# A change to a kernel

A Trainium2 kernel in raw Bass. Each change is traced through the code before it is run; then its result is given, and at the end why.

## The inputs

From the reference program:

~~~python
D_MODEL = 1024
BATCH = 1
SEQ = 512
DEPTH = 2
HEAD_DIM = 64
A_HEADS = 6
A_PATTERNS = ((128, 1), (512, 4), (2048, 16))
B_HEADS = 6
C_Q_HEADS = 6
C_KV_HEADS = 2
C_GROUP = C_Q_HEADS // C_KV_HEADS
C_WINDOW = 128
N_BRANCHES = 3
A_WIDTH = A_HEADS * HEAD_DIM
B_WIDTH = B_HEADS * HEAD_DIM
C_Q_WIDTH = C_Q_HEADS * HEAD_DIM
C_KV_WIDTH = C_KV_HEADS * HEAD_DIM
IN_SIZES = (A_WIDTH, A_WIDTH, A_WIDTH, B_WIDTH, B_WIDTH, B_WIDTH, B_HEADS,
            C_Q_WIDTH, C_KV_WIDTH, C_KV_WIDTH, N_BRANCHES * D_MODEL)
IN_COLS = sum(IN_SIZES)
BLOCK = 128
ROPE_THETA = 10000.0
RMS_EPS = 1e-6
NEG_INF = -1e30
PEER_HEADS = 8
PEER_DK = 256
PEER_DK_HALF = PEER_DK // 2
N_KEYS = 128
N_EXPERTS = N_KEYS * N_KEYS
PEER_TOPK = 16
PEER_CHUNK = 128
kernel_name = "hybrid_dilated_fox_swasink_peer"
_drawn_inputs = setup_inputs
def setup_inputs(seed: int = 0) -> dict:
    key = jax.random.key(seed)
    ks = jax.random.split(key, 18)
    f32 = jnp.float32
    def nrm(k, shape, scale):
        return jax.random.normal(k, shape, f32) * scale
    return {
        "x": nrm(ks[0], (BATCH, SEQ, D_MODEL), 1.0),
        "positions": jnp.broadcast_to(jnp.arange(SEQ, dtype=jnp.int32), (BATCH, SEQ)),
        "norm1_g": 1.0 + nrm(ks[1], (DEPTH, D_MODEL), 0.05),
        "w_in": nrm(ks[2], (DEPTH, D_MODEL, IN_COLS), D_MODEL ** -0.5),
        "b_forget": 2.0 + nrm(ks[3], (DEPTH, B_HEADS), 0.5),
        "sinks": nrm(ks[4], (DEPTH, C_Q_HEADS), 0.5),
        "b_gate": nrm(ks[5], (DEPTH, N_BRANCHES, D_MODEL), 0.1),
        "w_br_a": nrm(ks[6], (DEPTH, A_WIDTH, D_MODEL), A_WIDTH ** -0.5),
        "w_br_b": nrm(ks[7], (DEPTH, B_WIDTH, D_MODEL), B_WIDTH ** -0.5),
        "w_br_c": nrm(ks[8], (DEPTH, C_Q_WIDTH, D_MODEL), C_Q_WIDTH ** -0.5),
        "w_out": nrm(ks[9], (DEPTH, D_MODEL, D_MODEL), D_MODEL ** -0.5),
        "norm2_g": 1.0 + nrm(ks[10], (DEPTH, D_MODEL), 0.05),
        "peer_wq": nrm(ks[11], (DEPTH, D_MODEL, PEER_HEADS * PEER_DK), D_MODEL ** -0.5),
        "peer_k1": nrm(ks[12], (DEPTH, N_KEYS, PEER_DK_HALF), PEER_DK_HALF ** -0.5),
        "peer_k2": nrm(ks[13], (DEPTH, N_KEYS, PEER_DK_HALF), PEER_DK_HALF ** -0.5),
        "peer_u": nrm(ks[14], (DEPTH, N_EXPERTS, D_MODEL), D_MODEL ** -0.5),
        "peer_v": nrm(ks[15], (DEPTH, N_EXPERTS, D_MODEL), PEER_HEADS ** -0.5),
        "final_g": 1.0 + nrm(ks[16], (D_MODEL,), 0.05),
    }
def setup_inputs(seed=0):
    import zlib
    import numpy as np
    out = dict(_drawn_inputs(seed))
    spreads = {}
    factors = {'sinks': 5.131}
    for name, (base, spread) in spreads.items():
        noise = np.random.default_rng([zlib.crc32(name.encode()), seed]).standard_normal(out[name].shape)
        drawn = base * np.exp(spread * noise) if base else spread * noise
        out[name] = __import__('jax').numpy.asarray(drawn.astype(out[name].dtype))
    for name, factor in factors.items():
        out[name] = (out[name] * factor).astype(out[name].dtype)
    return out
~~~

## The kernel

This version passes the check below. Parts that the changes do not touch are left out, as marked.

~~~python
from contextlib import ExitStack
import numpy as np
import concourse.bass as bass
from concourse import mybir
ALU = mybir.AluOpType
ACT = mybir.ActivationFunctionType
F32 = mybir.dt.float32
F32R = mybir.dt.float32r
I32 = mybir.dt.int32
U32 = mybir.dt.uint32
AX = mybir.AxisListType
P = 128
T, D = 512, 1024
NT, NK = T // P, D // P
DH = 64
HEADS = 6
HP = HEADS // 2
TOPK = 16
PH = 8
RMS_EPS = 1e-6
SCALE = DH ** -0.5
MASKED = -1e30 / SCALE
CW = 2048
KV_CHUNKS, KV_COLS = 2, 4 * DH
KVW = NK // 2 * KV_COLS
PROJ_CHUNKS, PROJ_PARTS, PROJ_COLS = 4, 2, 454
F_COL, QA_COL, VA_COL = 0, 2 * HEADS, 2 * HEADS + 5 * P
OUT_PARTS = 2
EARLY, EARLY_CHUNKS = 4, 2
C_ATT, C_MRG, C_OUT, C_WQ, C_U, C_V = KV_CHUNKS + HP * PROJ_CHUNKS, NK * 3, 4, PH, 64, 64
# ... lines 31 to 33 left out
P_U = P_WQ + C_WQ // 2
P_V = P_U + C_U // 2
PAIRS = P_V + C_V // 2
# ... lines 37 to 39 left out
HB, F_BANK = (0, 1, 2, 4, 5, 6), 3
# ... lines 41 to 46 left out
TURN_BANK, O_BANK, GATE_BANK = 2, 3, 4
OUT_BANK = (2, 3, 0, 1), (4, 5, 6, 7)
PRE_SLOTS = 2
SLOTS = PRE_SLOTS + 2 * NW
FILLED = SLOTS - 1
PROJ_GROUPS = PROJ_CHUNKS * NT * NK // 2
EARLY_GROUPS, EARLY_FIRST, EARLY_LAST = EARLY * NK, 3, 5
SPLIT_HI_AT, SPLIT_LO_AT = {0: 0, 3: 1, 6: 2, 9: 3}, {1: 0, 4: 1, 7: 2, 10: 3}
LAST_HI_AT, LAST_LO_AT = {0: 0, 7: 1}, {1: 0, 8: 1}
# ... lines 56 to 64 stand in the diff
TD = NDT * P
ROWED = NT - 1
E = 32
TU = TD - E
# ... lines 69 to 99 stand in the diff
PI_BELOW = float(np.nextafter(np.float32(np.pi), np.float32(0)))
def wait_alone(eng, sem, value, passed):
    eng.wait_ge(sem, value)
    eng.sem_inc(passed, 1)
class Count:
    def __init__(self, sem):
        self.sem, self.n = sem, 0
# ... lines 107 to 110 left out
class Chain:
    def __init__(self, eng, sem, before, per, passed=None):
        self.eng, self.sem, self.before, self.per, self.n = eng, sem, before, per, 0
        self.passed = passed
    def __call__(self, ins):
        self.n += 1
        ins.then_inc(self.sem, 1)
        if self.passed:
            wait_alone(self.eng, self.sem, self.before + self.n, self.passed)
        else:
            self.eng.wait_ge(self.sem, self.before + self.n)
    def end(self):
        assert self.n == self.per, (self.n, self.per)
# ... lines 124 to 128 left out
def early_groups(i):
    if i <= PRE_SLOTS:
        return EARLY_FIRST * i
    spread = EARLY_GROUPS - EARLY_FIRST * PRE_SLOTS - EARLY_LAST
    return EARLY_GROUPS if i > SLOTS else EARLY_FIRST * PRE_SLOTS + spread * (i - PRE_SLOTS) // (SLOTS - PRE_SLOTS)
def merge_chunk(M):
    return EARLY_CHUNKS + M // 2 if M < EARLY else M
def blocks(br, qi):
# ... lines 137 to 143 stand in the diff
            return to.enter_context(nc.sbuf_tensor(name, shape, dt))
        def sem(name):
            return ctx.enter_context(nc.semaphore(name))
        ps = [ctx.enter_context(nc.psum_tensor(f"bank{i}", [P, T], F32)) for i in range(8)]
        h = sb("h", [P, NT, D])
        xT_hi, xT_lo = sb("xT_hi", [P, NK, T], F32R), sb("xT_lo", [P, NK, T], F32R)
        raw = [sb(f"raw{s}", [P, CW]) for s in range(2)]
# ... lines 151 to 156 stand in the diff
        final_g = raw[1][:, 0:D]
        bgate = sb("bgate_sb", [P, DEPTH, 3 * NK])
# ... lines 159 to 164 left out
        zero_r = sb("zero_r", [P, T], F32R)
# ... lines 166 to 174 left out
        kv = sb("kv", [P, NT, 4, 2, DH], to=heads)
# ... lines 176 to 186 left out
        acc, part = sb("acc", [P, T], to=merge), sb("part", [P, T], to=merge)
# ... lines 188 to 190 left out
        start = ExitStack()
        select_in = sb("select_in", [P, 2, P], to=start)
# ... lines 193 to 199 stand in the diff
        ids_e = sb("ids_e", [P, E], U32)
        act_e, g_e, w_e = sb("act_e", [P, E]), sb("g_e", [P, E]), sb("w_e", [P, E])
# ... lines 202 to 211 left out
        idx_t = sb("idx_t", [P, NT, 2, P], to=find)
        g_t, g_sum = sb("g_t", [P, NT, P], to=find), sb("g_sum", [P, NT * PH], to=find)
        find.close()
        table = ExitStack()
# ... lines 216 to 230 stand in the diff
        dve_passed, pool_passed, sp_passed, act_passed = (
            sem(n) for n in ("dve_passed", "pool_passed", "sp_passed", "act_passed"))
        raw_in = [sem(f"raw_in{s}") for s in range(2)]
        hi_done, lo_done, w_used = sem("hi_done"), sem("lo_done"), sem("w_used")
        hi0_done, lo0_done = sem("hi0_done"), sem("lo0_done")
        tables_link, tables_ready, angle_ready = sem("tables_link"), sem("tables_ready"), sem("angle_ready")
# ... lines 237 to 240 left out
        kv_ev, kv_link, v_copied, sink_link = sem("kv_ev"), sem("kv_link"), sem("v_copied"), sem("sink_link")
# ... lines 242 to 248 left out
        gate_ps, br_ps, sig_done, gated, acc_link, mg_hi_done, mg_lo_done, out_ps = (
            sem(n) for n in ("gate_ps", "br_ps", "sig_done", "gated", "acc_link", "mg_hi_done", "mg_lo_done", "out_ps"))
        q_ev, sc_ps, sc_ev = sem("q_ev"), sem("sc_ps"), sem("sc_ev")
        topk_link, look_link, shift_ready, exp_ready, idx_done, g_done, idx_ps, idx_ev = (
            sem(n) for n in ("topk_link", "look_link", "shift_ready", "exp_ready", "idx_done", "g_done", "idx_ps", "idx_ev"))
# ... lines 254 to 261 stand in the diff
        oh_done, g_ps, g_ev = sem("oh_done"), sem("g_ps"), sem("g_ev")
        gate_out = [sem(f"gate_out{s}") for s in range(2)]
        gate_ld = [sem(f"gate_ld{s}") for s in range(2)]
        act_ld = [sem(f"act_ld{s}") for s in range(2)]
        prod_done, w_hi_done, w_done, y_ps = (
            sem(n) for n in ("prod_done", "w_hi_done", "w_done", "y_ps"))
        final_in, out_ready, stored = sem("final_in"), sem("out_ready"), sem("stored")
# ... lines 269 to 275 stand in the diff
        block = ctx.enter_context(nc.Block())
        @block.sync
        def _(sp):
            for tt in X_TILES[0]:
                sp.dma_start(h[:, tt], a["x"][:, tt]).then_inc(x_in[tt], 16)
# ... lines 281 to 283 left out
            for l in range(DEPTH):
                lp, done = l * PAIRS, l * C_V
# ... lines 286 to 309 left out
                for s in range(KV_CHUNKS):
                    sp.wait_ge(lo_done, 2 * lp + s + 1)
# ... lines 312 to 318 stand in the diff
                    load_raw(lp + P_V - 5 + j // 2, j % 2)
                wait_alone(sp, g_ps, GROUPS * (l + 1) + G_RING, sp_passed)
# ... lines 321 to 341 left out
        def _(pool):
# ... lines 343 to 347 left out
            for l in range(DEPTH):
# ... lines 349 to 373 left out
                                           ALU.subtract).then_inc(lo_done if i else lo0_done, 1)
                wait_alone(pool, lo_done, 2 * (lp + P_U + J_G) + CR, pool_passed)
# ... lines 376 to 386 stand in the diff
        def _(act):
            def split_hi(p, s, n=CW):
                act.wait_ge(raw_in[s], 16 * p + 16)
                act.wait_ge(w_used, 2 * p + s + 1)
                act.activation(hi[s][:, 0:n], raw[s][:, 0:n], ACT.Copy).then_inc(hi_done, 1)
            def ahead(p, s, n=CW):
                split_hi(p + s, 1 - s, n)
            def tile(tt):
                return slice(tt * P, tt * P + P)
# ... lines 396 to 403 left out
            def squares(q):
                act.activation(rms[:, 0:1], eps[:], ACT.Sqrt)
                link = Chain(act, square_link, 2 * NT * q, 2 * NT)
# ... lines 407 to 417 left out
            for l in range(DEPTH):
# ... lines 419 to 449 left out
                for c in range(PROJ_CHUNKS):
                    p, s = lp + KV_CHUNKS // 2 + c // 2, c % 2
                    ahead(p, s)
                    if c == 3:
                        link = Chain(act, f_act, 2 * l, 2)
# ... lines 455 to 572 left out
                for st in range(FIND_STEPS):
                    if st + 1 not in HALVED:
                        ahead(lp + P_U + st // 2, st % 2)
                    if st == EXP_STEP:
                        act.wait_ge(shift_ready, l + 1)
                        act.dma_start(x_e[E_ROWS], a["norm_rows"][l, E_ROWS]).then_inc(norm_e_in, 16)
                        act.activation(g_t[:], g_t[:], ACT.Exp).then_inc(exp_ready, 1)
                    for i in range(2):
                        gelu(st // 2, st % 2, i)
                        if st + 2 in HALVED:
# ... lines 583 to 597 stand in the diff
                def store_gates(w):
                    act.wait_ge(g_ev, l * GROUPS + (w + 1) * PER_SLICE + G_RING)
                    act.dma_start(gate_d[w], gate_s[:, w % 2].rearrange("p i t -> p (i t)")).then_inc(gate_out[w % 2], 16)
                def onehots(q, n):
                    slot = q % G_RING
                    act.wait_ge(g_ps, l * GROUPS + q + 1)
                    for r in range(G_TOK):
                        t = q * G_TOK + r
                        last = act.activation(onehot[:, slot, r, 1], iota[:], ACT.Square, scale=-1.0, bias=idx2T[:, t:t + 1])
                    last.then_inc(oh_act_link, 1)
# ... lines 608 to 629 stand in the diff
                    act.wait_ge(w_used, 2 * (lp + P_V) + k + 1)
                    act.activation(w_hi[:, s], act_in[:, s], ACT.Copy).then_inc(w_hi_done, 1)
                with act.Fori(J_TAIL, C_U // 2) as j:
                    for s in range(2):
                        ahead(lp + P_U + j, s)
                        gelu(j, s, 0)
# ... lines 636 to 658 stand in the diff
            def split_lo(p, s, n=CW):
                dve.wait_ge(hi_done, 2 * p + s + 1)
                dve.tensor_tensor(lo[s][:, 0:n], raw[s][:, 0:n], hi[s][:, 0:n].bitcast(F32), ALU.subtract).then_inc(lo_done, 1)
            def ahead(p, s, n=CW):
                split_lo(p + s, 1 - s, n)
            dve.sem_inc(lo_done, CR)
# ... lines 665 to 669 left out
            def angles():
                link = Chain(dve, tables_link, 0, 12)
# ... lines 672 to 710 left out
            for l in range(DEPTH):
# ... lines 712 to 721 left out
                def rotate(link, rot, n, op):
                    ts = slice(op // 6 * 2, op // 6 * 2 + 2)
                    t1, t2 = rot[:, ts, :, 0], rot[:, ts, :, 1]
                    s_b, c_b = bc(sin[:, ts], 2, n), bc(cos[:, ts], 2, n)
                    t1s, t2s = (turned[:, i, 0:2 * n * 32].rearrange("p (t r d) -> p t r d", t=2, r=n) for i in range(2))
                    dst, a_, b_, how = ((t2s, t2, s_b, ALU.mult), (t1s, t1, s_b, ALU.mult), (t1, t1, c_b, ALU.mult),
                                        (t2, t2, c_b, ALU.mult), (t1, t1, t2s, ALU.subtract), (t2, t2, t1s, ALU.add))[op % 6]
                    link(dve.tensor_tensor(dst, a_, b_, how))
                for s in range(KV_CHUNKS):
# ... lines 731 to 743 stand in the diff
                for c in range(PROJ_CHUNKS):
                    if c == 3:
                        dve.wait_ge(f_ps, l + 1)
                        f_chain(dve.tensor_scalar(fg[:, 0], ps[F_BANK][0:F_ROWS, :], bforget[:, l:l + 1], None, ALU.add))
                        f_chain(dve.scalar_tensor_tensor(out=fg[:, 1], in0=fg[:, 0], scalar=-1.0, in1=fg[:, 0],
# ... lines 749 to 754 stand in the diff
                        rotate(link, rot, 6, op)
                link.end()
# ... lines 757 to 761 left out
                def attention(hp, last):
# ... lines 763 to 801 left out
                    for w in range(NW):
                        maxima(w)
                        at = LAST_LO_AT if last else SPLIT_LO_AT
# ... lines 805 to 849 left out
                for n in range(C_OUT):
                    s = n % 2
                    ahead(lp + P_OUT + n // 2, s)
                    for tt in range(NT if s else 0):
# ... lines 854 to 858 left out
                        hv = h[:, tt, r * T:(r + 1) * T]
# ... lines 860 to 863 left out
                                row_scale(2 * l + 1, tt - 1)
                row_scale(2 * l + 1, NT - 1)
# ... lines 866 to 872 stand in the diff
                    at = {}
                    for r in rows:
                        at[r] = found(dve.max(v(r)[:, 0:8], src(r)))
                    for r in rows:
                        dve.wait_ge(topk_link, at[r])
# ... lines 878 to 918 left out
                next_chunk = HALVED.stop
                def low_half():
                    if next_chunk == HALVED.stop:
                        wait_alone(dve, lo_done, 2 * (lp + P_U) + next_chunk + CR, dve_passed)
                    split_lo(lp + P_U + next_chunk // 2, next_chunk % 2)
                    return next_chunk + 1
                groups = lambda ap: ap.rearrange("p (x h k) -> p x h k", h=PH, k=TOPK)
                of_place = top_i[:].rearrange("p t x (h k) -> p (t x) h k", h=PH)
# ... lines 927 to 933 stand in the diff
                        dve.wait_ge(look_link, put.get(a - 2, looked.n))
                        at[a] = looked(dve.tensor_scalar(chosen[a % 2], slot_f, float(a), None, ALU.is_equal))
                    if a > 1:
# ... lines 937 to 943 stand in the diff
                looked(dve.tensor_reduce(g_sum[:], g_, AX.X, ALU.add))
                dve.wait_ge(look_link, looked.n)
                looked(dve.reciprocal(g_sum[:], g_sum[:]))
                for tt in range(NT):
                    dve.tensor_copy(idx_t[:, tt].rearrange("p x n -> p (x n)"), found_i[:, tt * 2 * P:(tt + 1) * 2 * P]).then_inc(idx_done, 1)
# ... lines 949 to 957 left out
                quarter = lambda kq: slice(kq * E, (kq + 1) * E)
# ... lines 959 to 965 left out
                dve.tensor_scalar(ids_e[:], w_e[:], P * P * l, None, ALU.add).then_inc(ids_done, 1)
                def extra_tokens():
                    dve.wait_ge(norm_e_in, 16 * (l + 1))
                    extra(dve.scalar_tensor_tensor(out=x_e[E_ROWS], in0=h[E_ROWS, E_TILE], scalar=rstd[E_ROWS, E_TILE:E_TILE + 1],
                                                   in1=x_e[E_ROWS], op0=ALU.mult, op1=ALU.mult))
                    for kq in range(KQ - 1):
# ... lines 972 to 994 stand in the diff
                for st in range(C_U - FIND_STEPS):
                    p, s = lp + P_U + J_G + st // 2, st % 2
# ... lines 997 to 1010 stand in the diff
                            dve.tensor_tensor(o[:, :, 1], bc(iota[:], 1, G_TOK), bc(idx2T[:, q * G_TOK:(q + 1) * G_TOK], 2, P),
                                              ALU.is_equal)
                        for r in range(G_TOK):
                            t = slice(q * G_TOK + r, q * G_TOK + r + 1)
                            last = dve.tensor_scalar(o[:, r, 0], iota[:], idx1T[:, t], gT[:, t], ALU.is_equal, ALU.mult)
                        last.then_inc(oh_done, 1)
# ... lines 1017 to 1023 stand in the diff
                    s, k, v = c % 2, l * C_V + c, l * V_LOADS + c // V_CHUNKS
# ... lines 1025 to 1029 left out
                    dve.tensor_tensor(a_, a_, g_in, ALU.mult).then_inc(prod_done, 1)
                    dve.wait_ge(w_hi_done, k + 1)
                    dve.tensor_tensor(w_lo[:, s], act_in[:, s], w_hi[:, s].bitcast(F32), ALU.subtract).then_inc(w_done, 1)
                weigh_step(0)
                assert n == U_ROW_OPS
# ... lines 1035 to 1044 stand in the diff
                assert n == ROW_OPS
                dve.wait_ge(row_done, ROW_OPS * (l + 1))
# ... lines 1047 to 1057 stand in the diff
        @block.tensor
        def _(pe):
            pe.sem_inc(w_used, CR)
            pe.sem_inc(sc_ps, CR)
            pe.sem_inc(idx_ps, 1)
# ... lines 1063 to 1066 left out
            def take(p, s):
                pe.wait_ge(lo_done, 2 * p + s + 1 + CR)
            def product(dst, a_, b_, first, last):
                pe.matmul(dst, a_[0], b_[0], start=first, stop=False)
                pe.matmul(dst, a_[0], b_[1], start=False, stop=False)
                return pe.matmul(dst, a_[1], b_[0], start=False, stop=last)
            def chunk(s, width, k):
                return [x[:, 0:k * width].rearrange("p (k c) -> p k c", k=k) for x in (hi[s], lo[s])]
            def at(pair, *ix):
                return [x[(slice(None), *ix)] for x in pair]
            xT = (xT_hi, xT_lo)
            def tile(tt):
                return slice(tt * P, tt * P + P)
# ... lines 1080 to 1093 left out
            with pe.Fori(0, DEPTH) as l:
# ... lines 1095 to 1236 left out
                for M in range(C_MRG):
# ... lines 1238 to 1241 left out
                    if M < EARLY:
                        w, first = chunk(s, P, 2 * HP), M % 2 * HP
                    else:
                        w, first = chunk(s, P, NK + HP), NK
# ... lines 1246 to 1300 left out
                def experts(j, s, i, first=0, end=NK, halved=None):
                    k = l * C_U + 2 * j + s
                    if first == 0:
                        if halved is not None and i == 0:
                            pe.wait_ge(lo0_done, len(HALVED) * l + halved - 1)
                        elif halved is not None or i == 0:
                            take(lp + P_U + j, s)
                        pe.wait_ge((gelu0, gelu1)[i], k + 1)
                    w = chunk(s, P, 2 * NK)
                    for kk in range(first, end):
                        last = product(ps[i][:, 0:TU], at(w, i * NK + kk), at(xT, kk, slice(0, TU)), kk == 0, kk == NK - 1)
                    if end == NK:
                        last.then_inc(w_used if i else u0_ps, 1)
                for st in range(FIND_STEPS):
                    for i in range(2):
                        experts(st // 2, st % 2, i, halved=st if st in HALVED else None)
# ... lines 1317 to 1326 stand in the diff
                        pe.wait_ge(oh_act_done, by_act)
                    pe.wait_ge(g_ev, q + 1)
                    for r in range(G_TOK):
# ... lines 1330 to 1385 stand in the diff
    dist = t + (T - P) - s
    count = ((dist >= 0) & (dist <= P)).astype(np.float64)
    for dil in (4, 16):
        count += (dist >= 0) & (dist % dil == 0)
    mask_a = np.where(count > 0, np.log(np.maximum(count, 1)) / SCALE, MASKED)
    mask_b = np.where(dist >= 0, 0.0, MASKED)
    d2 = t + P - np.arange(2 * P)[None, :]
    mask_c = np.where((d2 >= 0) & (d2 < P), 0.0, MASKED)
    select = np.zeros((P, 2, P))
# ... lines 1395 to 1402 stand in the diff
           peer_wq, peer_k1, peer_k2, peer_u, peer_v, final_g):
    depth = w_in.shape[0]
    A = HEADS * DH
    at, n = {}, 0
    for name, size in (("qa", A), ("ka", A), ("va", A), ("qb", A), ("kb", A), ("vb", A), ("f", HEADS),
                       ("qc", A), ("kc", 2 * DH), ("vc", 2 * DH), ("gate", 3 * D)):
        at[name] = n
# ... lines 1410 to 1412 left out
    for l in range(depth):
# ... lines 1414 to 1419 left out
        for hp in range(HP):
# ... lines 1421 to 1427 left out
            part = np.zeros((NK, P, PROJ_PARTS * PROJ_COLS), np.float32)
            first = F_COL if hp == 0 else QA_COL
            part[:, :, first:first + len(cols)] = w[:, :, cols]
            part = part.reshape(2, NK // 2, P, PROJ_PARTS, PROJ_COLS).transpose(3, 0, 2, 1, 4)
# ... lines 1432 to 1480 left out
~~~

## The check

Each version is built for the chip and then run in the instruction-level simulator with its race detector on. The run must end, and the outputs must be finite and agree with the reference within bounds. A version can fail by a data race, a semaphore race, a deadlock, NaN or inf, wrong values, a read of memory that it has not written, or a refusal by the build. The simulator fills memory that was never written with NaN and refuses most reads of bytes that still belong to an earlier tile. The race detector takes semaphore waits and drains, with what follows from them, as order. Queue order serves between TensorE's matmuls and transposes, except in the row-tile case below; on another engine it does not order a compute instruction's write after an earlier compute instruction's read, whatever the distance. It also counts as data races, when nothing orders them, two engines on one PSUM bank and 32-partition quadrant, reads included; two matmuls from different row tiles of one tiling mode into one bank and quadrant; and two Pool instructions in which different Q7 cores both read or both write the same 16 partitions, the cores being counted from each operand's start partition. A wait on an engine's compute instruction covers its earlier compute instructions. Most reads of SBUF or PSUM bytes last written under another tensor's name are refused, padding included.

## Change 1, to the kernel above

~~~diff
--- before.py
+++ after.py
@@ -56,9 +56,9 @@
 EVICT_AT = {4: [(0, 0), (0, 1)], 5: [(0, 2)], 6: [(0, 3)], 10: [(1, 0)], 11: [(1, 1)], 12: [(1, 2), (1, 3)]}
 ROPE_AT = (8, 9, 11)
 X_TILES = (3, 0, 1, 2), (0, 1, 2, 3)
-X_BANKS = ((6, 7, 0, 1), (2, 3), (4, 5), ()), ((0, 1, 2, 3, 4), (5,), (6,), (7,))
-FIND_STEPS = 16
-EXP_STEP, IDX_AT = 9, {14: (0,), 15: (1, 2)}
+X_BANKS = ((0, 1, 2, 3), (4, 5), (6, 7), ()), ((0, 1, 2, 3, 4), (5,), (6,), (7,))
+FIND_STEPS = 14
+EXP_STEP, IDX_AT = 7, {13: (0, 1, 2)}
 NEAR, FAR = 4, 4
 CANDS = NEAR * TOPK + (TOPK - NEAR) * FAR
 NDT = NT - 1
@@ -69,31 +69,34 @@
 KQ = P // E
 E_TILE, E_ROWS = NDT - 1, slice(P - E, P)
 G_RING, G_PER_STEP, G_TOK = 4, 3, 4
-GROUPS = TD // G_TOK
-G_STEPS = GROUPS // G_PER_STEP
+GROUPS = TU // G_TOK
+G_STEPS = -(-GROUPS // G_PER_STEP)
+G_SHORT = G_STEPS * G_PER_STEP - GROUPS
 J_G = FIND_STEPS // 2
 J_TAIL = J_G + G_STEPS // 2
 SLICE = 32
-SLICES = TD // SLICE
+SLICES = TU // SLICE
 PER_SLICE = SLICE // G_TOK
 V_LOADS, I_PER_LOAD = 16, 8
 V_CHUNKS = C_V // V_LOADS
 NR = 7
-ROW_OPS = E + 2 * P
-G_ROWS, TAIL_STEPS = 3, C_U - FIND_STEPS - G_STEPS
-ROWS_IN_G = G_ROWS * (G_STEPS - 1)
-FIRST_ROWS = 104
-U_ROW_OPS = E + FIRST_ROWS
-TAIL_ROWS = U_ROW_OPS - ROWS_IN_G
+ROW_OPS = 2 * (E + P)
+U_ROW_OPS = E + P
+ROWS_IN_G, TAIL_STEPS = 96, C_U - FIND_STEPS - G_STEPS
 V_ROW_OPS = ROW_OPS - U_ROW_OPS
 V_ROW_CHUNKS = C_V - 2
-E_GELU, E_WEIGH, E_TURN, E_COPY = 12, 14, 20, 24
+OH_PER_LAYER = 2 * G_STEPS - G_SHORT + 1
+V_BLOCKS = (2, 3, 4, 5, 6, 7, 0, 1)
+E_GELU, E_WEIGH = 12, 14
 OH_ACT = (1, 2)
 HALF = CW // 2
+def group(st, b):
+    return st * G_PER_STEP + b - G_SHORT
+def by_act(st, b):
+    return 2 * st + b - G_SHORT + 1
 HALVED = range(2, 10)
-LOOK_PER_CHUNK = 3
+LOW_HALF_AT = (4, 7, 10, 12)
 GATE_PARTS = 4
-FIRST_PAIR, REST_PAIR = 0, 8
 TWO_PI = 2 * np.pi
 ROUND = 1.5 * 2.0 ** 23
 PI_PARTS = (6.28125, 0.00193500518798828125, TWO_PI - 6.28125 - 0.00193500518798828125)
@@ -137,7 +140,7 @@
     return list(range(max(0, qi - 1) if br == 2 else 0, qi + 1))
 def build(nc, a, out):
     DEPTH = a["bgate"].shape[1]
-    act_d = nc.dram_tensor("act_d", (C_U, P, 2 * TD), F32, kind="Internal").ap()
+    act_d = nc.dram_tensor("act_d", (C_U, P, 2 * TU), F32, kind="Internal").ap()
     gate_d = nc.dram_tensor("gate_d", (SLICES, P, P * SLICE), F32, kind="Internal").ap()
     with ExitStack() as ctx:
         def sb(name, shape, dt=F32, to=ctx):
@@ -151,6 +154,7 @@
         hi = [sb(f"hi{s}", [P, CW], F32R) for s in range(2)]
         lo = [sb(f"lo{s}", [P, CW], F32R) for s in range(2)]
         ident, iota = sb("ident_sb", [P, P]), sb("iota_sb", [P, P])
+        spread = sb("spread_sb", [P, P])
         mask = {0: sb("mask_a", [P, T]), 1: sb("mask_b", [P, T]), 2: sb("mask_c", [P, 2 * P])}
         select = sb("select_sb", [P, 2, P], F32R)
         norm_g = sb("norm_g", [P, 2 * DEPTH, NK])
@@ -193,7 +197,7 @@
         start.close()
         idx1T, idx2T = sb("idx1T", [P, TD]), sb("idx2T", [P, TD])
         gT = sb("gT", [P, TD])
-        act_s = sb("act_s", [P, 2, 2, TD])
+        act_s = sb("act_s", [P, 2, 2, TU])
         x_row = sb("x_row", [P, D])
         ids = sb("ids", [P, P], U32)
         act_row, g_row, w_row = sb("act_row", [P, P]), sb("g_row", [P, P]), sb("w_row", [P, P])
@@ -216,15 +220,16 @@
         gate_s = sb("gate_s", [P, 2, P, SLICE], to=table)
         onehot = sb("onehot", [P, G_RING, G_TOK, 2, P], to=table)
         rows = sb("rows", [P, NR + 1, D], to=table)
-        x_e = rows[:, NR]
+        x_e = y_e = rows[:, NR]
         scores = rows[:].rearrange("p r d -> p (r d)").rearrange("p (h b t n) -> p h b t n", h=PH, b=2, t=NT)
         slot_f, found_i = rows[:, 0], rows[:, 1].bitcast(U32)
         chosen = [rows[:, 2], rows[:, 3]]
         table.close()
         weigh = ExitStack()
         gate_in = sb("gate_in", [P, 2, SLICES, I_PER_LOAD, SLICE], to=weigh)
-        w_lo, w_hi = sb("w_lo", [P, 2, 2, TD], F32R, weigh), sb("w_hi", [P, 2, 2, TD], F32R, weigh)
-        act_in = sb("act_in", [P, 2, 2, TD], to=weigh)
+        w_lo, w_hi = sb("w_lo", [P, 2, 2, TU], F32R, weigh), sb("w_hi", [P, 2, 2, TU], F32R, weigh)
+        act_in = sb("act_in", [P, 2, 2, TU], to=weigh)
+        yT = gate_in[:, 0].rearrange("p q i t -> p (q i t)").rearrange("p (k t) -> p k t", k=NK)
         weigh.close()
         first_in, ident_in, consts_in = sem("first_in"), sem("ident_in"), sem("consts_in")
         x_in = [sem(f"x_in{t}") for t in range(NT)]
@@ -254,8 +259,9 @@
         u0_ps, gelu0, gelu1 = sem("u0_ps"), sem("gelu0"), sem("gelu1")
         norm_in, x_row_done, ids_done, row_done = (sem(n) for n in ("norm_in", "x_row_done", "ids_done", "row_done"))
         row_gelu, row_weighed = sem("row_gelu"), sem("row_weighed")
-        norm_e_in, e_link, e_gelu, e_weighed, e_ps, e_turned = (
-            sem(n) for n in ("norm_e_in", "e_link", "e_gelu", "e_weighed", "e_ps", "e_turned"))
+        norm_e_in, e_link, e_gelu, e_weighed = (
+            sem(n) for n in ("norm_e_in", "e_link", "e_gelu", "e_weighed"))
+        v_ps, yT_act, yT_dve = sem("v_ps"), sem("yT_act"), sem("yT_dve")
         oh_act_link, oh_act_done = sem("oh_act_link"), sem("oh_act_done")
         rows_in = [sem(f"rows_in{r}") for r in range(NR)]
         act_out = [sem(f"act_out{s}") for s in range(2)]
@@ -269,7 +275,7 @@
         CR = 2
         first_loads = [(pos_i, a["pos"]), (sin, a["inv_freq"]), (select_in, a["select"])]
         ident_loads = [(ident, a["ident"]), (norm_g, a["norm_g"])]
-        loads = [(iota, a["iota"]), (mask[0], a["mask_a"]), (mask[1], a["mask_b"]), (mask[2], a["mask_c"]),
+        loads = [(iota, a["iota"]), (spread, a["spread"]), (mask[0], a["mask_a"]), (mask[1], a["mask_b"]), (mask[2], a["mask_c"]),
                  (bgate, a["bgate"]), (bforget, a["bforget"]), (sink, a["sink"]),
                  (keysT, a["keysT"])]
         CONSTS = 16 * len(loads)
@@ -312,7 +318,7 @@
                     sp.dma_start(raw[s][:, 0:KVW], a["stream"][2 * lp + s, :, 0:KVW]).then_inc(raw_in[s], 16)
                 load_weights(KV_CHUNKS // 2, P_V - 5)
                 for s in range(2):
-                    wait_alone(sp, gate_out[s], 16 * (SLICES // 2) * (l + 1), sp_passed)
+                    wait_alone(sp, gate_out[s], 16 * ((SLICES + 1 - s) // 2) * (l + 1), sp_passed)
                 wait_alone(sp, g_ev, GROUPS * (l + 1) + G_RING, sp_passed)
                 for j in range(2 * GATE_PARTS):
                     first_gates(j // GATE_PARTS, j % GATE_PARTS)
@@ -376,11 +382,11 @@
                 split_lo(lp + P_U + J_G, 0)
                 wait_alone(pool, ids_done, 2 * l + 2, pool_passed)
                 for n in range(ROW_OPS):
-                    N, k = ROW_OPS * l + n, (n - E) % P
+                    N, k = ROW_OPS * l + n, n % U_ROW_OPS
                     if N >= NR:
                         wait_alone(pool, row_done, N - NR + 1, pool_passed)
-                    which = ids_e[:, n:n + 1] if n < E else ids[:, k:k + 1]
-                    pool.indirect_dma_start(rows[:, N % NR], None, a["u_rows" if n < E + P else "v_rows"],
+                    which = ids_e[:, k:k + 1] if k < E else ids[:, k - E:k - E + 1]
+                    pool.indirect_dma_start(rows[:, N % NR], None, a["u_rows" if n < U_ROW_OPS else "v_rows"],
                                             bass.IndirectOffsetOnAxis(which, 0)
                                             ).then_inc(rows_in[N % NR], 16)
         @block.scalar
@@ -583,15 +589,15 @@
                             hi_half(st + 2, i)
                     for tt in IDX_AT.get(st, ()):
                         act.wait_ge(idx_ps, l * NDT + tt + 2)
-                        act.activation(idx1T[:, tile(tt)], ps[2 + tt % 2][:, 0:P], ACT.Copy)
-                        act.activation(idx2T[:, tile(tt)], ps[2 + tt % 2][:, P:2 * P], ACT.Copy)
-                        act.activation(gT[:, tile(tt)], ps[2 + tt % 2][:, 2 * P:3 * P], ACT.Copy).then_inc(idx_ev, 1)
+                        act.activation(idx1T[:, tile(tt)], ps[2 + tt][:, 0:P], ACT.Copy)
+                        act.activation(idx2T[:, tile(tt)], ps[2 + tt][:, P:2 * P], ACT.Copy)
+                        act.activation(gT[:, tile(tt)], ps[2 + tt][:, 2 * P:3 * P], ACT.Copy).then_inc(idx_ev, 1)
                     store_act(st // 2, st % 2)
                 def g_evac(q):
                     w, sl = q // PER_SLICE // 2, q // PER_SLICE % 2
                     act.wait_ge(g_ps, l * GROUPS + q + 1 + G_RING)
                     if q % PER_SLICE == 0 and not w == l == 0:
-                        act.wait_ge(gate_out[sl], 16 * (l * SLICES // 2 + w))
+                        act.wait_ge(gate_out[sl], 16 * (l * ((SLICES + 1 - sl) // 2) + w))
                     src = ps[4 + q % G_RING][:].rearrange("p (t i) -> p i t", t=G_TOK)
                     dst = gate_s[:, sl, :, q % PER_SLICE * G_TOK:(q % PER_SLICE + 1) * G_TOK]
                     act.activation(dst, src, ACT.Copy).then_inc(g_ev, 1)
@@ -608,22 +614,25 @@
                     act.wait_ge(oh_act_link, n)
                     act.activation(onehot[:, slot, :, 1], onehot[:, slot, :, 1], ACT.Relu, scale=-1.0,
                                    bias=one[:, 0:1]).then_inc(oh_act_done, 1)
+                wait_alone(act, idx_ev, NDT * (l + 1) + 1, act_passed)
                 for st in range(G_STEPS):
                     j, s = J_G + st // 2, st % 2
                     ahead(lp + P_U + j, s)
                     for b in OH_ACT:
-                        onehots(st * G_PER_STEP + b, len(OH_ACT) * (G_STEPS * l + st) + b)
+                        if group(st, b) >= 0:
+                            onehots(group(st, b), OH_PER_LAYER * l + by_act(st, b))
                     if st == E_GELU:
                         act.wait_ge(row_done, ROW_OPS * l + E)
                         act.activation(w_e[:], act_e[:], ACT.Gelu).then_inc(e_gelu, 1)
                     for b in range(G_PER_STEP):
-                        q = st * G_PER_STEP + b
+                        q = group(st, b)
                         if b < 2:
                             gelu(j, s, b)
-                        g_evac(q)
+                        if q >= 0:
+                            g_evac(q)
                         if b == 1:
                             store_act(j, s)
-                        if q % PER_SLICE == PER_SLICE - 1:
+                        if q >= 0 and q % PER_SLICE == PER_SLICE - 1:
                             store_gates(q // PER_SLICE)
                 def weights_hi(k, s):
                     act.wait_ge(prod_done, l * C_V + k + 1)
@@ -636,23 +645,21 @@
                         gelu(j, s, 1)
                         store_act(j, s)
                 weights_hi(0, 0)
-                def gelu_rows(first, end):
-                    act.wait_ge(row_done, ROW_OPS * l + E + end)
-                    act.activation(w_row[:, first:end], act_row[:, first:end], ACT.Gelu).then_inc(row_gelu, 1)
+                act.wait_ge(row_done, ROW_OPS * l + U_ROW_OPS)
+                act.activation(w_row[:], act_row[:], ACT.Gelu).then_inc(row_gelu, 1)
                 def v_steps(j, last_pair=False):
                     for s in range(2):
                         if not (last_pair and s == 1):
                             ahead(lp + P_V + j, s)
                             weights_hi(2 * j + s + 1, 1 - s)
-                gelu_rows(0, FIRST_ROWS)
-                with act.Fori(0, REST_PAIR) as j:
-                    v_steps(j)
-                gelu_rows(FIRST_ROWS, P)
-                with act.Fori(REST_PAIR, C_V // 2 - 1) as j:
+                with act.Fori(0, C_V // 2 - 1) as j:
                     v_steps(j)
                 v_steps(C_V // 2 - 1, True)
                 if l + 1 < DEPTH:
                     split_hi(lp + PAIRS, 0, KVW)
+                for x in range(0, NK, 2):
+                    act.wait_ge(v_ps, NK * l + x + 1)
+                    act.activation(yT[:, V_BLOCKS[x]], ps[V_BLOCKS[x]][:, 0:TU], ACT.Copy).then_inc(yT_act, 1)
                 squares(2 * l + 2)
         @block.vector
         def _(dve):
@@ -731,13 +738,14 @@
                     ahead(lp, s, CW if s else KVW)
                 if l == 0:
                     angles()
-                dve.wait_ge(kv_ev, l + 1)
-                dve.wait_ge(tables_ready, 1)
-                link = Chain(dve, kv_link, 12 * l, 12, passed=dve_passed)
-                keys = kv[:, :, 0:2].rearrange("p t m c (x d) -> p t (m c) x d", x=2)
-                for op in range(12):
-                    rotate(link, keys, 4, op)
-                link.end()
+                def rotate_keys():
+                    dve.wait_ge(kv_ev, l + 1)
+                    dve.wait_ge(tables_ready, 1)
+                    turn = Chain(dve, kv_link, 12 * l, 12, passed=dve_passed)
+                    keys = kv[:, :, 0:2].rearrange("p t m c (x d) -> p t (m c) x d", x=2)
+                    for op in range(12):
+                        rotate(turn, keys, 4, op)
+                    turn.end()
                 rot = proj[:, :, QA_COL:QA_COL + 3 * P].rearrange("p t (r c d) -> p t r c d", r=6, c=2)
                 link = Chain(dve, rope_link, 12 * l * HP, 12)
                 f_chain = Chain(dve, f_link, 4 * l, 4)
@@ -749,6 +757,8 @@
                                                          op0=ALU.mult, op1=ALU.min))
                         dve.sem_inc(f_x, 1)
                     ahead(lp + KV_CHUNKS // 2 + c // 2, c % 2)
+                    if c == 0:
+                        rotate_keys()
                     if c == 2:
                         dve.wait_ge(proj_ev, 2 * NT * l * HP + NT)
                     for op in range(6 * (c - 2), 6 * (c - 1)) if c >= 2 else ():
@@ -866,7 +876,6 @@
                 x_split_lo(2 * l + 1)
                 dve.wait_ge(norm_in, 16 * (l + 1))
                 dve.wait_ge(xs_done, NT * (2 * l + 2))
-                dve.memset(act_s[:, :, :, TU:TD], 1.0)
                 dve.tensor_tensor(x_row[:], x_row[:], xs[:, ROWED], ALU.mult).then_inc(x_row_done, 1)
                 dve.wait_ge(x_row_done, l + 1)
                 def top16(rows, src, v, i, rest):
@@ -927,7 +936,6 @@
                 dve.wait_ge(look_link, looked.n)
                 looked(dve.tensor_copy(slot_f, slot_of[:].rearrange("p t x n -> p (t x n)")))
                 looked(dve.tensor_copy(groups(found_i), bc(of_place[:, :, :, 0], 3, TOPK)))
-                next_chunk = low_half()
                 at, put = {}, {}
                 for a in range(1, TOPK + 1):
                     if a < TOPK:
@@ -937,7 +945,7 @@
                         dve.wait_ge(look_link, put.get(a - 2, at[a - 1]))
                         put[a - 1] = looked(dve.copy_predicated(groups(found_i), groups(chosen[(a - 1) % 2].bitcast(U32)),
                                                                 bc(of_place[:, :, :, a - 1], 3, TOPK)))
-                    if a % LOOK_PER_CHUNK == 0 and next_chunk < FIND_STEPS:
+                    if a in LOW_HALF_AT:
                         next_chunk = low_half()
                 assert next_chunk == FIND_STEPS
                 dve.wait_ge(exp_ready, l + 1)
@@ -972,23 +980,31 @@
                         extra(dve.tensor_copy(x_e[quarter(kq)], x_e[E_ROWS]))
                     extra.end()
                 def row_op(n):
-                    N, k = ROW_OPS * l + n, slice((n - E) % P, (n - E) % P + 1)
+                    N, k = ROW_OPS * l + n, (n % U_ROW_OPS - E) % P
+                    k = slice(k, k + 1)
                     row = rows[:, N % NR]
                     dve.wait_ge(rows_in[N % NR], 16 * (N // NR + 1))
                     if n < E:
                         last = dve.tensor_tensor_reduce(row, row, x_e, 1.0, 0.0, ALU.mult, ALU.add, act_e[:, n:n + 1])
-                    elif n < E + P:
+                    elif n < U_ROW_OPS:
                         last = dve.tensor_tensor_reduce(row, row, x_row[:], 1.0, 0.0, ALU.mult, ALU.add, act_row[:, k])
+                    elif n < U_ROW_OPS + E:
+                        k = slice(n - U_ROW_OPS, n - U_ROW_OPS + 1)
+                        dve.wait_ge(row_done, ROW_OPS * l + n)
+                        if n == U_ROW_OPS:
+                            dve.wait_ge(e_weighed, l + 1)
+                            last = dve.tensor_scalar(y_e, row, w_e[:, k], None, ALU.mult)
+                        else:
+                            last = dve.scalar_tensor_tensor(out=y_e, in0=row, scalar=w_e[:, k], in1=y_e, op0=ALU.mult, op1=ALU.add)
                     else:
                         dve.wait_ge(row_done, ROW_OPS * l + n)
                         last = dve.scalar_tensor_tensor(out=h[:, ROWED], in0=row, scalar=w_row[:, k], in1=h[:, ROWED],
                                                         op0=ALU.mult, op1=ALU.add)
                     last.then_inc(row_done, 1)
-                def weigh_rows(part, first, end):
-                    dve.wait_ge(row_gelu, 2 * l + part + 1)
-                    dve.tensor_tensor(w_row[:, first:end], w_row[:, first:end], g_row[:, first:end],
-                                      ALU.mult).then_inc(row_weighed, 1)
-                    dve.wait_ge(row_weighed, 2 * l + part + 1)
+                def weigh_rows():
+                    dve.wait_ge(row_gelu, l + 1)
+                    dve.tensor_tensor(w_row[:], w_row[:], g_row[:], ALU.mult).then_inc(row_weighed, 1)
+                    dve.wait_ge(row_weighed, l + 1)
                 dve.wait_ge(lo_done, 2 * (lp + P_U + J_G) + 1 + CR)
                 wait_alone(dve, idx_ev, NDT * (l + 1) + 1, dve_passed)
                 n = 0
@@ -997,14 +1013,10 @@
                     if st == E_WEIGH:
                         dve.wait_ge(e_gelu, l + 1)
                         dve.tensor_tensor(w_e[:], w_e[:], g_e[:], ALU.mult).then_inc(e_weighed, 1)
-                    if st == E_COPY:
-                        dve.wait_ge(e_ps, l + 1)
-                        for kq in range(KQ):
-                            last = dve.tensor_copy(gT[quarter(kq), TU:TD], ps[2][0:E, quarter(kq)])
-                        last.then_inc(e_turned, 1)
-                        dve.wait_ge(e_turned, l + 1)
                     for b in range(G_PER_STEP if st < G_STEPS else 0):
-                        q = st * G_PER_STEP + b
+                        q = group(st, b)
+                        if q < 0:
+                            continue
                         o = onehot[:, q % G_RING]
                         dve.wait_ge(g_ps, l * GROUPS + q + 1)
                         if b not in OH_ACT:
@@ -1017,7 +1029,7 @@
                     ahead(p, s)
                     if st == 0:
                         extra_tokens()
-                    while n < (G_ROWS * st if st < G_STEPS else ROWS_IN_G + (st + 1 - G_STEPS) * TAIL_ROWS // TAIL_STEPS):
+                    while n < (st * ROWS_IN_G // (G_STEPS - 1) if st < G_STEPS else ROWS_IN_G + (st + 1 - G_STEPS) * (U_ROW_OPS - ROWS_IN_G) // TAIL_STEPS):
                         row_op(n)
                         n += 1
                 def weigh_step(c):
@@ -1035,10 +1047,8 @@
                 for c in range(C_V - 1):
                     ahead(lp + P_V + c // 2, c % 2)
                     weigh_step(c + 1)
-                    if c == 2 * FIRST_PAIR:
-                        weigh_rows(0, 0, FIRST_ROWS)
-                    if c == 2 * REST_PAIR:
-                        weigh_rows(1, FIRST_ROWS, P)
+                    if c == 2:
+                        weigh_rows()
                     while n < U_ROW_OPS + min(c + 1, V_ROW_CHUNKS) * V_ROW_OPS // V_ROW_CHUNKS:
                         row_op(n)
                         n += 1
@@ -1047,11 +1057,14 @@
                 dve.sem_inc(h_done, 1)
                 if l + 1 < DEPTH:
                     split_lo(lp + PAIRS, 0, KVW)
+                for x in range(1, NK, 2):
+                    dve.wait_ge(v_ps, NK * l + x + 1)
+                    dve.tensor_copy(yT[:, V_BLOCKS[x]], ps[V_BLOCKS[x]][:, 0:TU]).then_inc(yT_dve, 1)
                 for tt in range(NDT):
                     dve.wait_ge(y_ps, NDT * l + tt + 1)
                     for nh in range(2):
                         hv = h[:, tt, nh * T:(nh + 1) * T]
-                        last = dve.tensor_tensor(hv, hv, ps[2 * tt + nh][:], ALU.add)
+                        last = dve.tensor_tensor(hv, hv, ps[2 + 2 * tt + nh][:], ALU.add)
                     last.then_inc(h_done, 1)
                     row_scale(2 * l + 2, tt)
                 row_scale(2 * l + 2, NDT)
@@ -1317,10 +1330,10 @@
                     for tt in IDX_AT.get(st, ()):
                         pe.wait_ge(idx_done, l * NT + tt + 1)
                         pe.wait_ge(g_done, l + 1)
-                        pe.wait_ge(idx_ev, l * NDT + max(tt - 1, 0) + 1)
-                        pe.transpose(ps[2 + tt % 2][:, 0:P], idx_t[:, tt, 0], ident[:])
-                        pe.transpose(ps[2 + tt % 2][:, P:2 * P], idx_t[:, tt, 1], ident[:])
-                        pe.transpose(ps[2 + tt % 2][:, 2 * P:3 * P], g_t[:, tt], ident[:]).then_inc(idx_ps, 1)
+                        pe.wait_ge(idx_ev, l * NDT + 1)
+                        pe.transpose(ps[2 + tt][:, 0:P], idx_t[:, tt, 0], ident[:])
+                        pe.transpose(ps[2 + tt][:, P:2 * P], idx_t[:, tt, 1], ident[:])
+                        pe.transpose(ps[2 + tt][:, 2 * P:3 * P], g_t[:, tt], ident[:]).then_inc(idx_ps, 1)
                 def gates_of(q, slot, by_act):
                     pe.wait_ge(oh_done, q + 1)
                     if by_act is not None:
@@ -1330,56 +1343,70 @@
                         o = onehot[:, slot, r]
                         last = pe.matmul(ps[4 + slot][:, tile(r)], o[:, 1], o[:, 0], start=True, stop=True)
                     last.then_inc(g_ps, 1)
-                def g_steps(it):
-                    for st in range(G_RING):
-                        for i in range(2):
-                            experts(J_G + it * (G_RING // 2) + st // 2, st % 2, i)
-                            for b in range(i, 2 * i + 1):
-                                q = st * G_PER_STEP + b
-                                by_act = len(OH_ACT) * (l * G_STEPS + it * G_RING + st) + b if b in OH_ACT else None
-                                gates_of(l * GROUPS + it * (G_RING * G_PER_STEP) + q, q % G_RING, by_act)
-                with pe.Fori(0, E_TURN // G_RING) as it:
-                    g_steps(it)
-                pe.wait_ge(e_weighed, l + 1)
-                pe.wait_ge(idx_ev, NDT * (l + 1) + 1)
-                pe.transpose(ps[2][0:E, 0:P], w_e[:], ident[:]).then_inc(e_ps, 1)
-                with pe.Fori(E_TURN // G_RING, G_STEPS // G_RING) as it:
-                    g_steps(it)
+                def g_step(st, it=None):
+                    ahead = 0 if it is None else it * G_RING
+                    j, s = J_G + st // 2, st % 2
+                    for i in range(2):
+                        experts(j if it is None else j + it * (G_RING // 2), s, i)
+                        for b in range(i, 2 * i + 1):
+                            q = group(st, b)
+                            if q >= 0:
+                                from_act = OH_PER_LAYER * l + 2 * ahead + by_act(st, b) if b in OH_ACT else None
+                                gates_of(l * GROUPS + G_PER_STEP * ahead + q, q % G_RING, from_act)
+                g_step(0)
+                with pe.Fori(0, (G_STEPS - 1) // G_RING) as it:
+                    for st in range(1, G_RING + 1):
+                        g_step(st, it)
+                for st in range(1 + (G_STEPS - 1) // G_RING * G_RING, G_STEPS):
+                    g_step(st)
                 with pe.Fori(J_TAIL, C_U // 2) as j:
                     for s in range(2):
                         for i in range(2):
                             experts(j, s, i)
-                pe.wait_ge(gelu0, C_U * (l + 1) + 1)
-                pe.wait_ge(gelu1, C_U * (l + 1) + 1)
                 pe.wait_ge(g_ev, GROUPS * (l + 1) + G_RING)
-                pe.wait_ge(e_turned, l + 1)
-                for bank in range(2 * NDT):
-                    pe.matmul(ps[bank][:], zero_r[:, 0:P], zero_r[:], start=True, stop=False)
-                def weighted(s, tt):
-                    v = chunk(s, T, 4)
-                    for nh in range(2):
+                def weighted(s, first=False, last=False):
+                    v = chunk(s, P, 2 * NK)
+                    for x, d in enumerate(V_BLOCKS):
+                        if first and x >= NK - 2:
+                            pe.wait_ge((gelu0, gelu1)[d], C_U * (l + 1) + 1)
                         for i in range(2):
-                            for wp, vp in ((w_hi, 0), (w_hi, 1), (w_lo, 0)):
-                                last = pe.matmul(ps[2 * tt + nh][:], wp[:, s, i, tile(tt)], v[vp][:, 2 * i + nh],
-                                                 start=False, stop=False)
-                    return last
-                def v_steps(j, last_pair):
+                            done = product(ps[d][:, 0:TU], at(v, i * NK + d), at((w_hi, w_lo), s, i),
+                                           first and i == 0, last and i == 1)
+                        if last:
+                            done.then_inc(v_ps, 1)
+                    return done
+                def v_steps(j, first=False):
                     for s in range(2):
                         take(lp + P_V + j, s)
                         pe.wait_ge(w_done, l * C_V + 2 * j + s + 1 + CR)
-                        if not (last_pair and s == 1):
-                            for tt in range(NDT):
-                                last = weighted(s, tt)
-                            last.then_inc(w_used, 1)
-                with pe.Fori(0, C_V // 2 - 1) as j:
-                    v_steps(j, False)
-                v_steps(C_V // 2 - 1, True)
+                        weighted(s, first and s == 0).then_inc(w_used, 1)
+                v_steps(0, True)
+                with pe.Fori(1, C_V // 2 - 1) as j:
+                    v_steps(j)
+                for s in range(2):
+                    take(lp + P_V + C_V // 2 - 1, s)
+                    pe.wait_ge(w_done, l * C_V + C_V - 1 + s + CR)
+                    last = weighted(s, last=s == 1)
+                    if s == 0:
+                        last.then_inc(w_used, 1)
+                pe.wait_ge(v_ps, NK * (l + 1))
+                pe.sem_inc(w_used, 1)
+                pe.wait_ge(row_done, ROW_OPS * l + U_ROW_OPS + E)
+                pe.wait_ge(yT_act, NK // 2 * (l + 1) - 1)
+                pe.wait_ge(yT_dve, NK // 2 * (l + 1) - 1)
+                for nh in range(2):
+                    pe.matmul(ps[2 * NDT + nh][:], spread[:], y_e[:, nh * T:(nh + 1) * T], start=True, stop=True)
+                def turn_back(d, tt):
+                    n = min(TU - tt * P, P)
+                    return pe.transpose(ps[2 + 2 * tt + d // 4][0:n, tile(d % 4)], yT[:, d, tt * P:tt * P + n], ident[:])
+                for d in V_BLOCKS[:NK - 2]:
+                    for tt in range(NDT):
+                        turn_back(d, tt)
+                pe.wait_ge(yT_act, NK // 2 * (l + 1))
+                pe.wait_ge(yT_dve, NK // 2 * (l + 1))
                 for tt in range(NDT):
-                    last = weighted(1, tt)
-                    if tt == NDT - 1:
-                        last.then_inc(w_used, 1)
-                    for nh in range(2):
-                        last = pe.matmul(ps[2 * tt + nh][:], zero_r[:, 0:P], zero_r[:], start=False, stop=True)
+                    for d in V_BLOCKS[NK - 2:]:
+                        last = turn_back(d, tt)
                     last.then_inc(y_ps, 1)
 def constants():
     t, s = np.arange(P)[:, None], np.arange(T)[None, :]
@@ -1395,8 +1422,10 @@
     rows = 32 * np.arange(HP)
     for hh in range(2):
         select[rows + hh, hh] = select[rows + 2 + hh, hh] = -1.0 / SCALE
+    spread = np.zeros((P, P))
+    spread[np.arange(P), P - E + np.arange(P) % E] = 1.0
     freq = np.float32(10000.0) ** (-np.arange(0, DH, 2, dtype=np.float32) / np.float32(DH))
-    f = {"mask_a": mask_a, "mask_b": mask_b, "mask_c": mask_c, "select": select, "ident": np.eye(P),
+    f = {"mask_a": mask_a, "mask_b": mask_b, "mask_c": mask_c, "select": select, "ident": np.eye(P), "spread": spread,
          "iota": np.broadcast_to(np.arange(P), (P, P)), "inv_freq": np.broadcast_to(freq, (P, NT, DH // 2))}
     return {k: np.ascontiguousarray(v, dtype=np.float32) for k, v in f.items()}
 def layout(x, positions, norm1_g, w_in, b_forget, sinks, b_gate, w_br_a, w_br_b, w_br_c, w_out, norm2_g,
~~~

### Trace

1. Hunks in order.
- Constants: `X_BANKS[0]`, `FIND_STEPS` 14, `IDX_AT` {13: (0,1,2)}, `GROUPS` 352/4 = 88, `G_STEPS` 30, `G_SHORT` 2, `SLICES` 11, `ROW_OPS` 320, `U_ROW_OPS` 160.
- `act_d`, `act_s`, `w_lo`, `w_hi` and `act_in` shrink to TU. `spread` is new, `y_e` is `rows[:, 7]`, and `yT` lies over `gate_in[:, 0]`.
- Semaphores: `e_ps` and `e_turned` go; `v_ps`, `yT_act` and `yT_dve` come.
- SP: `gate_out` totals. Pool: the gather list gains 32 rows of `v_rows` through `ids_e`.
- ACT: idx evacuation from banks 2 to 4, groups shifted by two, one row Gelu, `yT` copies.
- DVE: key rotation moved, memset gone, four low halves, extra V row ops, `yT` copies, y read from banks 2 to 7.
- PE: idx banks, `g_step`, V product turned round, spread matmul, transposes back. Constants: `spread`.

2. Do the shifted groups count right? `group(st, b)` = 3st+b-2. Step 0 gives only b=2 → 0; step 1 gives 1,2,3; step 29 gives 85,86,87. `by_act` gives 1 for (0,2), 2 and 3 for step 1, and 59 for (29,2), equal to `OH_PER_LAYER` = 60-2+1. PE runs `g_step(0)`, then it=0..6 over st 1..4 (steps 1 to 28), then 29. At it=6, st=4: j=9+12=21, s=0; step 29 gives j=21, s=1; `J_TAIL` = 7+15 = 22. The ring slot inside the loop is `q % G_RING`; both 88l and 12it are multiples of 4. The counts agree.

3. Gate slices: 88/8 = 11. `gate_out[0]` gets 6 stores and `gate_out[1]` gets 5 per layer, which is `(SLICES + 1 - s) // 2`. For slice 2w+sl, `g_evac` waits for w earlier stores of this layer plus the total of previous layers. Group 87 ends slice 10 and is stored. `first_gates` and `GATE_PARTS` = 4 are a question: 11 is not divisible by 4. The body is left out; whether the parts cut slices or partitions is not shown, so nothing rests on it.

4. Find steps. DVE splits chunks 10, 11, 12, 13 at a = 4, 7, 10, 12, so `next_chunk` ends at 14. Chunk 10 needs ACT's high half, made at st=9; ACT first passes st=7 on `shift_ready`. Chunk 13's high half comes at st=12 ahead of its Gelu. Then `exp_ready` was already given at st=7. Pool takes chunk 14 after `lo_done` 14+CR, and DVE starts ahead at 15. No cycle shows.

5. Is bank 4 overwritten while ACT still reads idx tile 2? The transposes put tile 2 in `ps[4]`, and group 0 also writes `ps[4]`. `gates_of` waits `oh_done`, which DVE gives only after `wait_alone(dve, idx_ev, NDT * (l + 1) + 1, ...)`, so after all three evacuations. ACT's new `idx_ev` wait also orders its read of `idx2T`. PE's single wait `idx_ev >= 3l+1` covers the previous layer, the DVE total showing a credit of one. Closed.

6. Row ops. n 0..31 use `ids_e` on U, 32..159 `ids` on U, 160..191 `ids_e` on V, 192..319 `ids` on V; DVE's `(n % 160 - 32) % 128` gives 0 at n=32 and n=192. G steps reach 96 at st=29; the tail adds 64 over 20 steps, giving 160, as the assert wants. ACT's `row_done >= E` at step 12 is met: step 11 has 11*96//29 = 36 rows. V rows: c=0 runs to 162, c=2 to 167, and row 192 first runs at c=12, after `weigh_rows` at c=2. ACT gives `row_gelu` after `row_done` 160, reached before `weigh_step(0)`; no circle.

7. `y_e` lies over `x_e`. Its first write, n=160, waits `row_done` 160, covering the reads of `x_e` by n<32, and `e_weighed`. Every later op waits the previous `row_done`, as the Trainium skill requires of a same-engine read after write in its VectorE page. The first op writes all 128 partitions and 1024 columns, so nothing stale is summed. PE waits `row_done` at 320l+192 before reading. The weigh set now takes 5632+3*1408 = 9856 floats, below `rows` at 8192+4096 = 12288, so `y_e` is not overlaid.

8. V product. `chunk(s, P, 16)` block i*8+d starts at column i*1024+d*128, the old 2i+nh layout cut finer. Stationary is v [128 experts, 128 columns], moving is w [128, 352], output [128 d, 352 tokens]. `product` makes hi·hi, hi·lo, lo·hi. Start is set once, on chunk 0 with i=0, per bank; each bank holds one group. The Trainium skill's PSUM page says such a start clears only its bank's bits over the quadrants written, so eight groups in eight banks coexist. Banks 4 to 7 are free by the `g_ev` wait, banks 0 and 1 by the `gelu0`/`gelu1` waits at x=6 and 7, and banks 2 and 3 through step 5.

9. Release counts. Chunk 62 increments `w_used`; chunk 63 uses `v_ps` eight times, then `pe.wait_ge(v_ps, NK * (l + 1))` and `pe.sem_inc(w_used, 1)`. One release per chunk remains. `w_done` for s=0 is 63+CR, matching 2*31+0+1+CR. ACT's `split_hi` of the next layer needs chunk 62's release only, given before PE waits on ACT. No deadlock.

10. `yT`. Slot 0 of `gate_in` holds 11*8*32 = 2816 = 8*352 floats. The visible divisor `V_CHUNKS` = 4 puts the last even load at chunks 56..59; the last chunks use slot 1. ACT and DVE copy after `v_ps`, which follows `w_done` and so those reads. ACT takes banks 2,4,6,0 and DVE 3,5,7,1, disjoint. Does PE write a bank being read? It waits 3 of 4 on each, leaving only banks 0 and 1 in reading, and writes 2..7. The last two blocks wait for 4.

11. Extra tokens. `spread` sends partition kq*32+e to row 96+e, summing the quarters, into `ps[6]` and `ps[7]`. Then tile 2 transposes write 96 partitions: 352-256 = 96, exactly quadrants 0 to 2, so rows 96 to 127 keep the spread sum. Blocks d fill bank 2+2tt+d//4, column tile d%4. DVE reads `ps[2 + 2 * tt + nh]` after `y_ps`, while PE writes only later tiles' banks.

12. `X_BANKS`: stage 0 takes the idle pair 0,1 and tile 0's 2,3, then 4,5 and 6,7; before, the idle pair was 6,7. The same shift as y. The loop using it is left out. Where `xs` lies relative to `yT` is also left out.

13. `rotate_keys` runs after the c=0 low half. That half needs ACT's high half, which needs kv chunk 1 used, already true when `kv_ev` comes. `turned` is next used by the `rot` rotations at c=2, after the chained key ops. Space: `spread` adds 512 bytes and `act_s` gives back 512. The removed memset covered columns that no longer exist.

14. No printed line yields a fault. The riskiest access is PE's transposes into banks 2 to 7 during the `yT` copies, closed by `pe.wait_ge(yT_act, NK // 2 * (l + 1) - 1)` and its DVE twin. The residual risk is in the omitted gate-loading and aliasing lines. The forecast is a pass.

Verdict before the run: it passes the check (chance of passing: 82 in 100).

### Result

The version passed the check.

## Why change 1 passed

A near version failed with a data race:

~~~text
RaceCondition: Single-core race (core 0)
READ(idx2T) without proper synchronization with prior op WRITE(idx2T) which is Activation instruction #430, but this READ is only synchronized with Activation instructions through #428.
Prior Instruction I-5299 : ACT Activation out=[dt.float32@idx2T_set:[[384, 128], [1, 128]]] in=[dt.float32@bank2_set+128:[[512, 128], [1, 128]], 0, 1, 0] func=ActivationFunctionType.Copy 
Current Instruction I-5317 : ACT Activation wait:S[g_ps]>=1 out=[dt.float32@onehot_set+128:[[4096, 128], [1, 128]]] in=[dt.float32@iota_sb_set:[[128, 128], [1, 128]], dt.float32@idx2T_set:[[384, 128], [1, 1]], -1, 0] func=ActivationFunctionType.Square 
~~~

From that version to this one:

~~~diff
--- before.py
+++ after.py
@@ -615,4 +615,5 @@
                     act.activation(onehot[:, slot, :, 1], onehot[:, slot, :, 1], ACT.Relu, scale=-1.0,
                                    bias=one[:, 0:1]).then_inc(oh_act_done, 1)
+                wait_alone(act, idx_ev, NDT * (l + 1) + 1, act_passed)
                 for st in range(G_STEPS):
                     j, s = J_G + st // 2, st % 2
~~~

The easiest break was ACT reading `idx2T` as the bias of its one-hot `Square` soon after writing it. The near version lacks only `wait_alone(act, idx_ev, NDT * (l + 1) + 1, act_passed)`. Its message pairs the copy from bank 2 into `idx2T` (I-5299, tile 0) with the first `Square` of group 0 (I-5317). That read waited only `g_ps` >= 1, which the `G_RING` credit likely meets at once (the increment is not printed; `g_evac` waits `q + 1 + G_RING`).

The passing kernel before had no such ACT wait. There PE waited `idx_ev` >= `l * NDT + max(tt - 1, 0) + 1` before tile 2's transposes, so tile 0 was evacuated before the `idx_ps` increment that ACT awaited. Change 1 gives each tile its own bank and weakens that wait to `l * NDT + 1`, which drops the chain.

The added wait restores order: with the credit of one, it passes after all three `gT` copies, each following its tile's `idx2T` copy. The rule, from the message and the VectorE skill page, is that queue order does not make a same-engine read after write safe. The page measured stale scalar operands on DVE and on ScalarE (an accumulator used as `scale`); this exact pair on a chip is not run.

The trace in hindsight. The forecast was right. Step 5 decided it: "ACT's new `idx_ev` wait also orders its read of `idx2T`". It gave that one clause and did not see that the weakened PE wait had removed the old protection; step 14 named the `yT` transposes as riskiest instead. The recounts hold: 88 groups, 59 ACT one-hots per layer, 320 row ops, row 192 at c=12, 2816 floats of `yT`. Steps 3, 12 and 13 rested on left-out lines: the `first_gates` body, the `X_BANKS` loop and the place of `xs`, and the kv release. For the simulator the pass settles those doubts.

To carry over. When a change gives tiles separate PSUM banks and loosens the producer's wait, check whether that wait also ordered an engine's own later reads of what it evacuated, scalar bias operands included.
